# A change to a kernel

A Trainium2 kernel in Tile. Each change is traced through the code before it is run; then its result is given, and at the end why.

## The inputs

From the reference program:

~~~python
D_MODEL = 1024
BATCH = 1
SEQ = 256
DEPTH = 2
N_A = DEPTH // 2
N_B = DEPTH - N_A
H_A = 16
NOPE_A = 64
ROPE_A = 32
V_A = 64
Q_LORA = 768
KV_LORA = 256
WIDTH_A = H_A * V_A
QBLOCK = 128
H_B = 16
HD_B = 64
WIDTH_B = H_B * HD_B
MOBA_BLOCK = 256
MOBA_TOPK = 3
QCHUNK = 8
THETA = 10000.0
LN_EPS = 1e-5
RMS_EPS = 1e-6
ALPHA = (2 * DEPTH) ** 0.25
BETA = (8 * DEPTH) ** (-0.25)
DEPTH_2 = 1
EPS = 1e-6
GRID_W = 64
D_MIX = D_MODEL
GLA_HEADS = 4
GLA_DK = 64
GLA_DV = 128
GLA_KEY_WIDTH = GLA_HEADS * GLA_DK
GLA_WIDTH = GLA_HEADS * GLA_DV
GLA_GATE_RANK = 16
GLA_GATE_NORM = 16.0
GLA_CHUNK = 64
ATT_HEADS = 8
ATT_KV_HEADS = 2
ATT_HEAD_DIM = 64
ATT_WIDTH = ATT_HEADS * ATT_HEAD_DIM
ATT_KV_WIDTH = ATT_KV_HEADS * ATT_HEAD_DIM
Q_BLOCK = 128
ROPE_THETA = 10000.0
N_GROUPS = 8
EXPERTS_PER_GROUP = 8
N_EXPERTS = N_GROUPS * EXPERTS_PER_GROUP
TOP_K = 2
D_EXPERT = 512
MOE_BLOCK = 128
D_IN = 2336
_drawn_inputs = setup_inputs
def setup_inputs(seed=0):
    out = dict(first_inputs(seed))
    for name, value in second_inputs(seed + 1).items():
        if name != "x":
            out[name + "_2"] = value
    return out
def setup_inputs(seed=0):
    import zlib
    import numpy as np
    out = dict(_drawn_inputs(seed))
    spreads = {}
    factors = {'mla_q_norm': 8.0,
     'mla_kv_norm': 8.0,
     'gla_up_fwd_bias_2': 3.324,
     'gla_up_bwd_bias_2': 2.951,
     'gla_out_gain_2': 6.815,
     'q_norm_gain_2': 3.028,
     'k_norm_gain_2': 4.171,
     'att_out_gain_2': 3.177,
     'norm2_gain_2': 2.891,
     'b_group_2': 6.954,
     'b_expert_2': 8.0,
     'final_gain_2': 2.834}
    for name, (base, spread) in spreads.items():
        noise = np.random.default_rng([zlib.crc32(name.encode()), seed]).standard_normal(out[name].shape)
        drawn = base * np.exp(spread * noise) if base else spread * noise
        out[name] = __import__('jax').numpy.asarray(drawn.astype(out[name].dtype))
    for name, factor in factors.items():
        out[name] = (out[name] * factor).astype(out[name].dtype)
    return out
~~~

## The kernel

This version passes the check below. Parts that the changes do not touch are left out, as marked.

~~~python
import math
from contextlib import ExitStack
import numpy as np
import concourse.bass as bass
import concourse.tile as tile
from concourse import mybir
from concourse.bass import ds
F32 = mybir.dt.float32
F32R = mybir.dt.float32r
BF = mybir.dt.bfloat16
I32 = mybir.dt.int32
AF = mybir.ActivationFunctionType
OP = mybir.AluOpType
AX = mybir.AxisListType
PSUM = bass.MemoryType.PSUM
SP = mybir.EngineType.SP
T = 256
D = 1024
ALPHA = 4.0 ** 0.25
LN_EPS = 1e-5
EPS = 1e-6
NEG = -1.0e30
N_EXPERTS = 64
CAP = 32
MAX_EXTRA = 16
RING = 8
RING_ORDER = (3, 5, 2, 4, 7, 1, 0, 6)
NPAIR = RING // 2
NDOWN = 3
NSPLIT = 4
LAST_DOWN = ((0, 3072), (3072, 4096))
def _layout(entries):
    off, table = 0, {}
    for name, n in entries:
        table[name] = (off, n)
        off += n
    return table, off
CA, CA_N = _layout([("mask", 128), ("cosA", 64), ("sinA", 64), ("cosB", 128), ("sinB", 128)])
CC, CC_N = _layout([("M1f", 128), ("M1b", 128), ("M3f", 128), ("M3b", 128), ("M4f", 128), ("M4b", 128),
                    ("chunk", 2), ("mf", 128), ("mb", 128), ("C1", 128), ("C2", 128)])
CM, CM_N = _layout([("strict", 128), ("iota32", 32), ("w64", 64), ("w8", 8), ("u64", 64), ("eid", 64)])
def _consts():
    f = np.float32
    t = np.arange(T, dtype=f)
    def tok(a):
        return a.reshape(2, 128, -1).transpose(1, 0, 2).reshape(128, -1)
    def rope(dim):
        inv = f(10000.0) ** (-np.arange(0, dim, 2, dtype=f) / f(dim))
        ang = t[:, None] * inv[None, :]
        c, s = np.cos(ang), np.sin(ang)
        return tok(np.concatenate([c, c], 1)), tok(np.concatenate([-s, s], 1))
    p = np.arange(128)
    a = np.zeros((128, CA_N), f)
    def put(dst, table, name, v):
        o, n = table[name]
        dst[:, o:o + n] = v
# ... lines 57 to 77 left out
    col = np.tile(np.arange(64), 4).astype(f)
# ... lines 79 to 93 left out
def block_kernel(tc, x, xt, w_in_a, w_ga_a, w_uq, w_ukv, w_o_a, w_moba, w_o_b, ln, cols, w_in_c, w_zk, up_aug,
# ... lines 95 to 97 left out
    V, S, G, PE = nc.vector, nc.scalar, nc.gpsimd, nc.tensor
    dma = nc.sync.dma_start
    ctx = ExitStack()
    def pool(name, bufs, **kw):
        return tc.tile_pool(name=name, bufs=bufs, reuse_waits="tile", **kw)
# ... lines 103 to 105 left out
    def cst(t, table, name, a=0, b=None):
        o, n = table[name]
        return t[:, o + a:o + (n if b is None else b)]
    idle, owner, wanted = list(range(RING)), {}, []
    def raw_slot(dtype=F32):
        i = idle.pop(0 if not wanted else idle.index(wanted.pop(0)))
        s = ring[i].tile([128, 4096], dtype, name="w")
        owner[id(s)] = (i, s)
        return s
    def give(*views):
        for v in views:
            idle.append(owner.pop(id(v))[0])
    def arena_of(s):
        off = [0]
        def take(n, parts=128):
            o = off[0]
            off[0] += n
            assert off[0] <= s.shape[-1]
            return s[:parts, o:o + n]
        owner[id(take)] = (owner.pop(id(s))[0], take) if id(s) in owner else None
        return take
    def arena(dtype=F32):
        return arena_of(raw_slot(dtype))
    rot = {}
    def set_rot(name, views):
        rot[name] = [list(views), 0]
    def turn_of(name):
        r = rot[name]
        r[1] += 1
        return r[0][(r[1] - 1) % len(r[0])]
    def slot(kt, n):
        s = raw_slot()
        v = s[:, :kt * n].rearrange("p (k n) -> p k n", k=kt)
        owner[id(v)] = (owner.pop(id(s))[0], v)
        return v
    def row_bcast(ap, n, off=0):
        return bass.AP(tensor=ap.tensor, offset=ap.offset + off, ap=[[0, 128], [1, n]])
    def dump(name, ap):
        if dbg is not None and name in dbg:
            dma(dbg[name], ap)
# ... lines 146 to 149 left out
    ident = keep.tile([128, 128], F32, name="ident")
    cols_t = keep.tile([128, 40], F32, name="cols_t")
    ones_b = keep.tile([128, 128], BF, name="ones_b")
    res = keep.tile([128, 2, D], F32, name="res")
    cm = keep.tile([128, CM_N], F32, name="cm")
    strict_b = keep.tile([128, 128], BF, name="strict_b")
    io = keep.tile([128, 32], F32, name="io")
    ca = keep.tile([128, CA_N], F32, name="ca")
    ident_b = fk.tile([128, 128], BF, name="ident_b")
    mask_b = fk.tile([128, 128], BF, name="mask_b")
    ones_f = fk.tile([128, 1], F32, name="ones_f")
    V.memset(ones_f, 1.0)
    G.memset(ones_b, 1.0)
    def route_consts():
        dma(cm, cst_m)
        G.tensor_copy(strict_b, cst(cm, CM, "strict"))
        G.tensor_scalar(io, cst(cm, CM, "iota32"), -1000.0, None, op0=OP.add)
    gq_col, gkv_col, g1_col = cols_t[:, 0:6], cols_t[:, 6:8], cols_t[:, 8:16]
    gmix_col, g2_col, g2n_col = cols_t[:, 16:24], cols_t[:, 24:32], cols_t[:, 32:40]
    def rsqrt(pool, dst, src, n):
        t = pool.tile([128, 24], F32, name="rs_t")[:, :n]
        V.tensor_scalar(dst.bitcast(I32), src.bitcast(I32), -0.5, float(0x5F1FFFF9), op0=OP.mult, op1=OP.add)
        c = 0.375 * 0.703952253
        V.tensor_tensor(t, dst, dst, OP.mult)
        V.scalar_tensor_tensor(t, t, -c, src, op0=OP.mult, op1=OP.mult)
        V.scalar_tensor_tensor(dst, t, c * 2.38924456, dst, op0=OP.add, op1=OP.mult)
        V.tensor_tensor(t, dst, dst, OP.mult)
        V.scalar_tensor_tensor(t, t, 64.0 / 9.0, src, op0=OP.mult, op1=OP.mult)
        V.scalar_tensor_tensor(t, t, -10.0 / 3.0, t, op0=OP.add, op1=OP.mult)
        V.scalar_tensor_tensor(dst, t, 5.0, dst, op0=OP.add, op1=OP.mult)
    small = front.enter_context(pool("small", 5))
    ps = front.enter_context(pool("ps", 2, space=PSUM))
    def split_w(w, kt, nn, lo_on=(V,), room=None):
        per = min(kt, max(1, 1024 // nn))
        parts = []
        for k0 in range(0, kt, per):
            n = min(per, kt - k0)
            hi, lo = ((wsp.tile([128, 1024], F32R, name=nm)[:, :n * nn] if room is None else room[i](n * nn))
                      .rearrange("p (k n) -> p k n", k=n) for i, nm in enumerate(("wh", "wl")))
            S.activation(hi, w[:, k0:k0 + n, :], AF.Copy)
            lo_on[len(parts) // per % len(lo_on)].tensor_tensor(lo, w[:, k0:k0 + n, :], hi.bitcast(F32), OP.subtract)
            parts += [(hi[:, i, :], lo[:, i, :]) for i in range(n)]
        return parts
    def new_acc(n, tag="acc"):
        return ps.tile([128, 512], F32, name=tag)[:, :n]
    def mm3(acc, xt, t, parts, k0=0, k1=None):
        xh, xl = xt
        last = len(parts) - 1
        for k in range(k0, last + 1 if k1 is None else k1):
            wh, wl = parts[k]
            a = xh[:, k, t * 128:(t + 1) * 128]
            b = xl[:, k, t * 128:(t + 1) * 128]
            PE.matmul(acc, a, wh, start=k == 0, stop=False)
            PE.matmul(acc, a, wl, start=False, stop=False)
            PE.matmul(acc, b, wh, start=False, stop=k == last)
    def new_xt():
        return (xtp.tile([128, 8, T], F32R, name="xth"), xtp.tile([128, 8, T], F32R, name="xtl"))
    def arena_xt():
        a = arena(F32R)
        return tuple(a(2048).rearrange("p (k t) -> p k t", k=8) for _ in range(2)), a
    def flip_split(src, xt, k0, nk, t, scale=1.0, colscale=None, tag="tp"):
        hi, lo = xt
        sl = slice(t * 128, (t + 1) * 128)
        for j0 in range(0, nk, 4):
            n = min(4, nk - j0)
            pt = ps.tile([128, 512], F32, name=tag).rearrange("p (a b) -> p a b", a=4)
            for j in range(n):
                PE.transpose(pt[:, j, :], src[:, (j0 + j) * 128:(j0 + j + 1) * 128], ident)
            if colscale is None:
                h = hi[:, k0 + j0:k0 + j0 + n, sl]
# ... lines 220 to 232 left out
    def silu2(dst, acc, half=0.5):
        n = acc.shape[-1]
        th = turn_of("th")[:, :n]
        S.activation(th, acc, AF.Tanh, scale=half)
        V.scalar_tensor_tensor(dst, th, 1.0, acc, op0=OP.add, op1=OP.mult)
    flip_n = [0]
    def evac(dst, src):
        flip_n[0] += 1
        if flip_n[0] % 2:
            S.activation(dst, src, AF.Copy)
        else:
            V.tensor_copy(dst, src)
    def attend(n, groups, sums, causal):
        scs = []
        for items, _ in groups:
            m = len(items)
            sc = ps.tile([128, 512], F32, name="sc")[:, :m * n].rearrange("p (m n) -> p m n", m=m)
            if causal:
                PE.matmul(sc[:, :, n - 128:], ident_b, mask_b[:, None, :].to_broadcast([128, m, 128]), start=True, stop=False,
                          skip_group_check=True)
            scs.append(sc)
# ... lines 254 to 259 left out
    def weigh(n, sc, items, scale, sums):
        m = len(items)
        mx = small.tile([128, 4], F32, name="mx")[:, :m]
        nb = small.tile([128, 4], F32, name="nb")[:, :m]
# ... lines 264 to 274 left out
        pt = ps.tile([128, 4, 128], F32, name="tp")
        for j in range(m):
            for c in range(kt):
                PE.transpose(pt[:, j * kt + c, :], p[:, j, c * 128:(c + 1) * 128], ident)
        pT = turn_of("pT").rearrange("p (a b) -> p a b", a=4)
        evac(pT[:, :m * kt, :], pt[:, :m * kt, :])
# ... lines 281 to 283 left out
    def rope(x3, cos, sin, h, half):
        t1 = turn_of("rp")[:, :h * 2 * half].rearrange("p (h d) -> p h d", h=h)
        t2 = turn_of("rp")[:, :h * 2 * half].rearrange("p (h d) -> p h d", h=h)
        cb = cos[:, None, :].to_broadcast([128, h, 2 * half])
        G.tensor_tensor(t1, x3, cb, OP.mult)
        for a, b in ((0, half), (half, 0)):
            G.tensor_tensor(t2[:, :, a:a + half], x3[:, :, b:b + half],
                            sin[:, None, a:a + half].to_broadcast([128, h, half]), OP.mult)
        G.tensor_tensor(x3, t1, t2, OP.add)
    lnw = [None]
    def load_ln(layer):
        if lnw[0] is not None:
            give(lnw[0])
        s = raw_slot()
        dma(s[:, 0:D], row_bcast(ln, D, layer * D))
        dma(s[:, D:2 * D], row_bcast(ln, D, (2 + layer) * D))
        lnw[0] = s
    ln_st = {}
    def add_resid(acc, t, c, stats):
        z = res[:, t, c * 512:(c + 1) * 512]
        V.scalar_tensor_tensor(z, z, ALPHA, acc, op0=OP.mult, op1=OP.add)
        if c == 0:
            ln_st[t] = small.tile([128, 2, 6], F32, name="bst")
        V.bn_stats(ln_st[t][:, c, :], z)
    def layer_norm(t, after_half):
        mv = small.tile([128, 2], F32, name="mv")
        V.bn_aggr(mv, ln_st[t])
        ve = small.tile([128, 1], F32, name="ve")
        V.tensor_scalar(ve, mv[:, 1:2], 1.0, LN_EPS, op0=OP.mult, op1=OP.add)
        r = small.tile([128, 1], F32, name="lnr")
        rsqrt(small, r, ve, 1)
        for c in range(2):
            sl = slice(c * 512, (c + 1) * 512)
            z = res[:, t, sl]
            V.scalar_tensor_tensor(z, z, mv[:, 0:1], lnw[0][:, sl], op0=OP.subtract, op1=OP.mult)
            V.scalar_tensor_tensor(z, z, r, lnw[0][:, D + c * 512:D + (c + 1) * 512], op0=OP.mult, op1=OP.add)
            after_half(t, c)
    def load_out(w_dram):
        return [load(w_dram, c, 8, 512) for c in range(2)]
    def out_proj(ws, oT, done_chunk, done_tile):
        room = arena(F32R), arena(F32R)
        parts = [split_w(ws[0], 8, 512), split_w(ws[1], 8, 512, room=room)]
        give(*ws)
        for t in range(2):
            for c in range(2):
                acc = new_acc(512)
                mm3(acc, oT, t, parts[c])
                done_chunk(acc, t, c)
            done_tile(t)
        give(*room)
    gate2 = fk.tile([128, 2, D], F32, name="gate2")
    xraw, win = raw_slot(), [slot(8, 512), slot(8, 512)]
    xr = xraw[:, :2048].rearrange("p (k t) -> p k t", k=8)
    for c in (1, 0):
# ... lines 338 to 341 left out
        if c:
            dma(cols_t, cols)
    dma(ident, cst_i)
    dma(ca, cst_a)
    wukv = slot(2, 2048)
# ... lines 347 to 352 left out
    give(xraw)
    G.tensor_copy(ident_b, ident)
    G.tensor_copy(mask_b, cst(ca, CA, "mask"))
    (cqh, cql), cq_room = arena_xt()
# ... lines 357 to 361 left out
    for c in (1, 0):
# ... lines 363 to 365 left out
        for k, (wh, wl) in enumerate(parts):
            for f4 in range(4):
                fs = slice(f4 * 128, (f4 + 1) * 128)
                o = accs[f4 // 2][:, f4 % 2, :]
                PE.matmul(o, wh[:, fs], xT[0][:, k, :], start=k == 0 and f4 % 2 == 0, stop=False, skip_group_check=True)
                PE.matmul(o, wh[:, fs], xT[1][:, k, :], start=False, stop=False, skip_group_check=True)
                PE.matmul(o, wl[:, fs], xT[0][:, k, :], start=False, stop=k == 7 and f4 % 2 == 1, skip_group_check=True)
        for f4 in range(4):
            f = c * 4 + f4
# ... lines 375 to 385 left out
    def load(w_dram, c, kt, n):
        w = slot(kt, n)
        dma(w, w_dram[c].rearrange("p (k n) -> p k n", k=kt))
        return w
    def load_gate(c):
        return load(w_ga_a, c, 8, 352)
    def load_uq(g):
        return load(w_uq, g, 6, 384)
# ... lines 394 to 408 left out
    for t in range(2):
        dma(res[:, t, :], x[t * 128:(t + 1) * 128, :])
    gate_chunk(0, gw[0])
    ssp = ps.tile([128, 512], F32, name="pv")
# ... lines 413 to 415 left out
    ms = small.tile([128, 4], F32, name="ms")
    V.tensor_scalar(ms[:, 0:2], ssp[:, 0:2], 1.0 / 768, EPS, op0=OP.mult, op1=OP.add)
    V.tensor_scalar(ms[:, 2:4], ssp[:, 2:4], 1.0 / 256, EPS, op0=OP.mult, op1=OP.add)
    rA = fk.tile([128, 4], F32, name="rA")
    rsqrt(small, rA, ms, 4)
    sA = fk.tile([128, 2], F32, name="sA")
# ... lines 422 to 425 left out
    def finish_group(g, t, pv, sums):
        rs = small.tile([128, 4], F32, name="rs")
        V.reciprocal(rs, sums)
        gs = gate2[:, t, g * 256:(g + 1) * 256].rearrange("p (h d) -> p h d", h=4)
        G.tensor_tensor(gs, gs, rs[:, :, None].to_broadcast([128, 4, 64]), OP.mult)
        V.tensor_tensor(gs, pv.rearrange("p (h d) -> p h d", h=4), gs, OP.mult)
        flip_split(gate2[:, t, g * 256:(g + 1) * 256], oT, 2 * g, 2, t, scale=0.5)
# ... lines 433 to 441 left out
    for g in range(4):
# ... lines 443 to 473 left out
        for t in range(2):
            for src, dst in ((ktok, kT), (qtok, qT)):
                pt = ps.tile([128, 4, 128], F32, name="tp")
                for h in range(4):
                    PE.transpose(pt[0:96, h, :], src[t][:, h, :], ident)
                evac(dst[0:96, :, t * 128:(t + 1) * 128], pt[0:96])
        for t in range(2):
            n = 128 * (t + 1)
            sums = small.tile([128, 4], F32, name="sums")
            pv = ps.tile([128, 512], F32, name="pv")[:, 0:256]
            def item(h):
                return (qT[0:96, h, t * 128:(t + 1) * 128], kT[0:96, h, 0:n], [vtok[c][:, h, :] for c in range(t + 1)],
                        pv[:, h * 64:(h + 1) * 64], h)
# ... lines 487 to 493 left out
    def load_moba(g):
        return load(w_moba, 2 * g, 8, 512), load(w_moba, 2 * g + 1, 8, 512)
    def to_x1T(t, c):
        if x1T[0] is None:
            x1T[0] = new_xt()
        flip_split(res[:, t, c * 512:(c + 1) * 512], x1T[0], 4 * c, 4, t)
    moba_w = {0: load_moba(0)}
    out_proj(wo, oT, lambda acc, t, c: add_resid(acc, t, c, None), lambda t: layer_norm(t, to_x1T))
    give(oT_room)
    dump("x1", res)
    xB = x1T[0]
    oT, oT_room = arena_xt()
# ... lines 506 to 516 left out
    for g in range(4):
# ... lines 518 to 543 left out
        for t in range(2):
            for src, dst in ((ktok, kT), (qtok, qT)):
                pt = ps.tile([128, 4, 128], F32, name="tp")
                for j in range(2):
                    PE.transpose(pt[:, j, :], src[t][:, 2 * j:2 * j + 2, :], ident)
                evac(dst[:, 0:2, t * 128:(t + 1) * 128], pt[:, 0:2, :])
        for t in range(2):
            n = 128 * (t + 1)
            sums = small.tile([128, 4], F32, name="sums")
            pv = ps.tile([128, 512], F32, name="pv")[:, 0:256]
# ... lines 554 to 568 left out
    def to_uT(t, c):
        if uT[0] is None:
            uT[0] = new_xt()
        flip_split(res[:, t, c * 512:(c + 1) * 512], uT[0], 4 * c, 4, t, colscale=g1_col)
    wzk, wqk = load(w_zk, 0, 8, 288), load(w_in_c, 0, 8, 512)
    out_proj(wo, oT, lambda acc, t, c: add_resid(acc, t, c, None), lambda t: layer_norm(t, to_uT))
    give(oT_room, lnw[0])
    dump("x2", res)
    if dbg is not None and "h" not in dbg and "Y" not in dbg and "full" not in dbg:
        front.close()
# ... lines 579 to 598 left out
    r1 = fk.tile([128, 3, 2], F32, name="r1")
    ss1 = fk.tile([128, 2, 2], F32, name="ss1")
    for t in range(2):
        for c in range(2):
            jk = turn_of("jk")
            S.activation(jk, res[:, t, c * 512:(c + 1) * 512], AF.Square, accum_out=ss1[:, t, c:c + 1])
        ms1 = small.tile([128, 1], F32, name="ms1")
        V.tensor_tensor(ms1, ss1[:, t, 0:1], ss1[:, t, 1:2], OP.add)
# ... lines 607 to 610 left out
    def proj_c(w, done, lo_on=(V,)):
        n = w.shape[-1]
        parts = split_w(w, 8, n, lo_on)
        give(w)
        for t in range(2):
            acc = new_acc(n)
            mm3(acc, uT[0], t, parts)
            done(acc, t, r1[:, 0, t:t + 1])
    gg2 = fk.tile([128, 2, 512], F32, name="gg2")
# ... lines 620 to 630 left out
    ssa = fk.tile([128, 2, 10], F32, name="ssa")
    rqk = fk.tile([128, 2, 10], F32, name="rqk")
    sqa = fk.tile([128, 2, 8], F32, name="sqa")
# ... lines 634 to 645 left out
    def turn(x3, n, u, t):
        t2 = turn_of("tu").rearrange("p (h d) -> p h d", h=8)[:, :n]
        t24 = t2.rearrange("p h (i two) -> p h i two", two=2)
        x4 = x3.rearrange("p h (i two) -> p h i two", two=2)
        w2 = tab[:, u, t, 1, :].rearrange("p (i two) -> p i two", two=2)
        for a, b in ((0, 1), (1, 0)):
            G.tensor_tensor(t24[:, :, :, a], x4[:, :, :, b], w2[:, None, :, a].to_broadcast([128, n, 32]), OP.mult)
        t1 = turn_of("tu").rearrange("p (h d) -> p h d", h=8)[:, :n]
        V.tensor_tensor(t1, x3, tab[:, u, t, None, 0, :].to_broadcast([128, n, 64]), OP.mult)
        V.tensor_tensor(x3, t1, t2, OP.add)
    def heads_ready(x3, n, i0, t, r):
        sqt = turn_of("jk").rearrange("p (h d) -> p h d", h=8)[:, :n]
        S.activation(sqt, x3, AF.Square)
        V.tensor_reduce(ssa[:, t, i0:i0 + n], sqt, axis=AX.X, op=OP.add)
        V.tensor_scalar(ssa[:, t, i0:i0 + n], ssa[:, t, i0:i0 + n], 1.0 / 64, EPS, op0=OP.mult, op1=OP.add)
        rsqrt(small, rqk[:, t, i0:i0 + n], ssa[:, t, i0:i0 + n], n)
    def done_aq(acc, t, r):
        x3 = aq[:, t]
        S.activation(x3, acc.rearrange("p (h d) -> p h d", h=8), AF.Copy, scale=r)
        heads_ready(x3, 8, 0, t, r)
        V.tensor_scalar(sqa[:, t, :], rqk[:, t, 0:8], 0.125, None, op0=OP.mult)
        turn(x3, 8, 0, t)
        pt = ps.tile([128, 4, 128], F32, name="tp")
        for j in range(4):
            PE.transpose(pt[:, j, :], x3[:, 2 * j:2 * j + 2, :], ident)
        evac(qTa[:, :, t * 128:(t + 1) * 128], pt)
    def done_akv(acc, t, r):
# ... lines 673 to 680 left out
        pt = ps.tile([128, 4, 128], F32, name="tp")
        for j in range(2):
            PE.transpose(pt[:, j, :], kd[:, j], ident)
        evac(kTa[:, 0:2, t * 128:(t + 1) * 128], pt[:, 0:2, :])
    def done_zk(acc, t, r):
        S.activation(ztok[:, t, :, 0:16], acc[:, 0:32].rearrange("p (d n) -> p d n", d=2), AF.Copy, scale=r)
        pt = ps.tile([128, 4, 128], F32, name="tp")
        for d in range(2):
            PE.transpose(pt[0:17, d, :], ztok[:, t, d, :], ident)
        V.tensor_copy(zT[:, :, t * 128:(t + 1) * 128], pt[0:17, 0:2, :])
        done_akv(acc[:, 32:288], t, r)
# ... lines 692 to 694 left out
    dp = ps.tile([128, 512], F32, name="pv")[:, 0:16].rearrange("p (h n) -> p h n", h=4)
    for t in range(2):
        zp = ps.tile([128, 512], F32, name="sc")
# ... lines 698 to 713 left out
    for t in range(2):
        for nm in ("M1", "M3", "M4"):
            bp = ps.tile([128, 512], F32, name="sc")
# ... lines 717 to 725 left out
    def done_qk(acc, t, r):
        S.activation(gqk[:, t, 0:256], acc[:, 0:256], AF.Copy, scale=r1[:, 1, t:t + 1])
        V.tensor_scalar(gqk[:, t, 256:512], acc[:, 256:512], r, None, op0=OP.mult)
# ... lines 729 to 737 left out
    for t in range(2):
# ... lines 739 to 746 left out
        pt = ps.tile([128, 4, 128], F32, name="tp")
        for h in range(4):
            PE.transpose(pt[:, h, :], q4[:, h], ident)
        evac(q4T[:, :, t * 128:(t + 1) * 128], pt)
        for r in range(2):
            rr = slice(r * 64, r * 64 + 64)
            kp = ps.tile([128, 512], F32, name="pv" if r else "sc").rearrange("p (h v) -> p h v", h=4)
# ... lines 754 to 769 left out
    sso = fk.tile([128, 2, 4], F32, name="sso")
    ro = fk.tile([128, 2, 4], F32, name="ro")
    for t in range(2):
        eT = {}
        for nm, sg, off in (("qe", 1.0, 0), ("ke", -1.0, 256)):
# ... lines 775 to 777 left out
            pt = ps.tile([128, 4, 128], F32, name="tp")
            for i in range(4):
                PE.transpose(pt[:, i, :], e_[:, i * 128:(i + 1) * 128], ident)
            eT[nm] = a3v[t * 4 + (2 if nm == "qe" else 3)].rearrange("p (a b) -> p a b", a=4)
            evac(eT[nm], pt)
        scm = []
        for p_ in range(2):
            pp = slice(p_ * 64, p_ * 64 + 64)
            sc = ps.tile([128, 512], F32, name="sc").rearrange("p (d j c) -> p d j c", d=2, j=2)
            for d in range(2):
                for j in range(2):
                    PE.matmul(sc[:, d, j, :], eT["ke"][pp, d * 2 + j, :], eT["qe"][pp, d * 2 + j, :], start=True, stop=True)
            m_ = a4t[:, 3072 + p_ * 512:3584 + p_ * 512].rearrange("p (d j c) -> p d j c", d=2, j=2)
            G.memset(m_, 0.0)
            for d in range(2):
                V.copy_predicated(m_[:, d], mi[:, d:d + 1, :].to_broadcast([128, 2, 128]), sc[:, d])
            scm.append(m_)
        op = ps.tile([128, 512], F32, name="pv").rearrange("p (h v) -> p h v", h=4)
        for h in range(4):
            j, p_ = divmod(h, 2)
            for d in range(2):
                PE.matmul(op[:, h, :], scm[p_][:, d, j, :], gv[:, t, h * 128:(h + 1) * 128],
                          start=h == 0 and d == 0, stop=False, skip_group_check=True)
        for h in range(4):
            for r in range(2):
                n = 2 * t + r
                PE.matmul(op[r * 64:r * 64 + 64, h, :], q4T[:, h, n * 64:(n + 1) * 64], st[n][:, h, :],
                          start=False, stop=h == 3, skip_group_check=True)
        for h in range(4):
            jk = turn_of("jk")[:, 0:128]
            S.activation(jk, op[:, h, :], AF.Square, accum_out=sso[:, t, h:h + 1])
        V.tensor_copy(mix[:, t, 0:512].rearrange("p (h v) -> p h v", h=4), op)
        V.tensor_scalar(sso[:, t, :], sso[:, t, :], 1.0 / 128, EPS, op0=OP.mult, op1=OP.add)
        rsqrt(small, ro[:, t, :], sso[:, t, :], 4)
        V.tensor_scalar(ro[:, t, :], ro[:, t, :], r1[:, 2, t:t + 1], None, op0=OP.mult)
    give(a1, a2, a3, a4)
    proj_c(waq, done_aq)
    wanted[:] = [6]
    wo = [load(w_out, 0, 8, 512)]
    ssm = fk.tile([128, 2], F32, name="ssm")
    rm = fk.tile([128, 2], F32, name="rm")
    def gqa(t):
        sums = small.tile([128, 8], F32, name="sums8")
        pv = ps.tile([128, 512], F32, name="pv")
        for kvh in range(2):
            groups = []
            for par in range(2):
                pp = slice(par * 64, par * 64 + 64)
                items = []
                for j in range(2):
                    h = 4 * kvh + 2 * j + par
                    items.append((qTa[pp, h // 2, t * 128:(t + 1) * 128], kTa[pp, kvh, :],
                                  [av[:, c, kvh, :] for c in range(2)], pv[:, h * 64:(h + 1) * 64], h))
                h0 = 4 * kvh + par
                groups.append((items, sqa[:, t, h0:h0 + 3:2]))
            attend(T, groups, sums, False)
        rs = small.tile([128, 8], F32, name="rs8")
        V.reciprocal(rs, sums)
        o_ = mix[:, t, 512:1024]
        V.tensor_tensor(o_.rearrange("p (h d) -> p h d", h=8), pv.rearrange("p (h d) -> p h d", h=8),
                        rs[:, :, None].to_broadcast([128, 8, 64]), OP.mult)
        jk = turn_of("jk")
        S.activation(jk, o_, AF.Square, accum_out=ssm[:, t:t + 1])
        V.tensor_scalar(ssm[:, t:t + 1], ssm[:, t:t + 1], 1.0 / 512, EPS, op0=OP.mult, op1=OP.add)
        rsqrt(small, rm[:, t:t + 1], ssm[:, t:t + 1], 1)
        V.tensor_scalar(o_, o_, rm[:, t:t + 1], None, op0=OP.mult)
    gqa(0)
    gqa(1)
    proj_c(wg, lambda acc, t, r: silu2(gg2[:, t], acc, r1[:, 2, t:t + 1]))
    wanted[:] = [0]
    wo.append(load(w_out, 1, 8, 512))
    mixT = new_xt()
    wo_parts = [split_w(w, 8, 512) for w in wo]
    give(*wo)
    for t in range(2):
        g4 = gg2[:, t].rearrange("p (h v) -> p h v", h=4)
        m4 = mix[:, t, 0:512].rearrange("p (h v) -> p h v", h=4)
        G.tensor_tensor(m4, m4, ro[:, t, :, None].to_broadcast([128, 4, 128]), OP.mult)
        V.tensor_tensor(m4, m4, g4, OP.mult)
        flip_split(mix[:, t, 0:512], mixT, 0, 4, t, colscale=gmix_col, tag="acc")
    dump("mix", mix)
    set_rot("hT", [mix[:, 0, 0:512], mix[:, 1, 0:512]])
    set_rot("jk", [mix[:, 0, 512:1024]])
    ssh = fk.tile([128, 2, 2], F32, name="ssh")
    r2 = keep.tile([128, 2], F32, name="r2")
    L = keep.tile([128, 2, 72], F32, name="L")
    wrt = fk.tile([128, 8, 72], F32, name="wrt")
    dma(wrt, w_rt)
    brt = fk.tile([128, 72], F32, name="brt")
    dma(brt, row_bcast(b_rt, 72))
    lps = {}
    def add_h(acc, t, c):
        hsl = res[:, t, c * 512:(c + 1) * 512]
        V.tensor_tensor(hsl, acc, hsl, OP.add)
        jk = turn_of("jk")
        S.activation(jk, hsl, AF.Square, accum_out=ssh[:, t, c:c + 1])
        pt = ps.tile([128, 4, 128], F32, name="tp")
        for j in range(4):
            PE.transpose(pt[:, j, :], hsl[:, j * 128:(j + 1) * 128], ident)
        hT = turn_of("hT").rearrange("p (a b) -> p a b", a=4)
        V.tensor_tensor(hT, pt, g2n_col[:, 4 * c:4 * c + 4, None].to_broadcast([128, 4, 128]), OP.mult)
        if c == 0:
            lps[t] = ps.tile([128, 512], F32, name="pv")[:, 0:72]
        for j in range(4):
            PE.matmul(lps[t], hT[:, j, :], wrt[:, 4 * c + j, :], start=c == 0 and j == 0, stop=c == 1 and j == 3)
        if c == 1:
            ms = small.tile([128, 1], F32, name="ms1")
            V.tensor_tensor(ms, ssh[:, t, 0:1], ssh[:, t, 1:2], OP.add)
            V.tensor_scalar(ms, ms, 1.0 / D, EPS, op0=OP.mult, op1=OP.add)
            rsqrt(small, r2[:, t:t + 1], ms, 1)
            V.scalar_tensor_tensor(L[:, t, :], lps[t], r2[:, t:t + 1], brt, op0=OP.mult, op1=OP.add)
    for c in range(2):
        accs = [new_acc(512) for _ in range(2)]
        for t in range(2):
            mm3(accs[t], mixT, t, wo_parts[c], 0, 4)
        for t in range(2):
            if c == 0:
                flip_split(mix[:, t, 512:1024], mixT, 4, 4, t, colscale=gmix_col)
            mm3(accs[t], mixT, t, wo_parts[c], 4)
            add_h(accs[t], t, c)
    w8, w64 = cst(cm, CM, "w8"), cst(cm, CM, "w64")
    early = arena_of(keep.tile([128, CA_N], F32, name="ca"))
    def tiny(n, name):
        return early(2 * n).rearrange("p (t n) -> p t n", t=2)
    gex, gse, m12, oh0, oh1 = tiny(8, "gex"), tiny(1, "gse"), tiny(2, "m12"), tiny(64, "oh0"), tiny(64, "oh1")
    gmx, eq, wm, e64, ngm = tiny(1, "gmx"), tiny(8, "eq"), tiny(3, "wm"), tiny(64, "e64"), tiny(1, "ngm")
    ex, den, gts = tiny(1, "ex"), tiny(1, "den"), tiny(2, "gts")
    Eb = keep.tile([128, 2, 64], BF, name="Eb")
    def choose(t):
        gl, el, g_, e_, o0, o1 = L[:, t, 0:8], L[:, t, 8:72], eq[:, t], e64[:, t], oh0[:, t], oh1[:, t]
        V.tensor_reduce(gmx[:, t], gl, axis=AX.X, op=OP.max)
        V.scalar_tensor_tensor(g_, gl, gmx[:, t], w8, op0=OP.is_equal, op1=OP.mult)
        V.tensor_reduce(wm[:, t, 0:1], g_, axis=AX.X, op=OP.max)
        V.tensor_scalar(g_, g_, wm[:, t, 0:1], NEG, op0=OP.not_equal, op1=OP.mult)
        V.tensor_tensor(e_.rearrange("p (g e) -> p g e", g=8), el.rearrange("p (g e) -> p g e", g=8),
                        g_[:, :, None].to_broadcast([128, 8, 8]), OP.add)
        V.tensor_reduce(m12[:, t, 0:1], e_, axis=AX.X, op=OP.max)
        V.scalar_tensor_tensor(o0, e_, m12[:, t, 0:1], w64, op0=OP.is_equal, op1=OP.mult)
        V.tensor_reduce(wm[:, t, 1:2], o0, axis=AX.X, op=OP.max)
        V.tensor_scalar(o0, o0, wm[:, t, 1:2], None, op0=OP.is_equal)
        V.scalar_tensor_tensor(e_, o0, 2.0 * NEG, e_, op0=OP.mult, op1=OP.add)
        V.tensor_reduce(m12[:, t, 1:2], e_, axis=AX.X, op=OP.max)
        V.scalar_tensor_tensor(o1, e_, m12[:, t, 1:2], w64, op0=OP.is_equal, op1=OP.mult)
        V.tensor_reduce(wm[:, t, 2:3], o1, axis=AX.X, op=OP.max)
        V.tensor_scalar(o1, o1, wm[:, t, 2:3], None, op0=OP.is_equal)
        V.tensor_tensor(Eb[:, t], o0, o1, OP.add)
    def gate_sums(t):
        G.tensor_scalar(ngm[:, t], gmx[:, t], -1.0, None, op0=OP.mult)
        S.activation(gex[:, t], L[:, t, 0:8], AF.Exp, bias=ngm[:, t], accum_out=gse[:, t])
    choose(0)
    give(b1, b2)
    dump("h", res)
    front.close()
    rings.close()
    if dbg is not None and "Y" not in dbg and "full" not in dbg:
        ctx.close()
        return
    moe = ExitStack()
    if dbg is not None:
        tc.print_pool_usage_by_space(bass.MemoryType.SB)
    pairs = [moe.enter_context(pool(f"pair{i}", 1)) for i in range(NPAIR)]
    downs = moe.enter_context(pool("downs", NDOWN))
    pm = moe.enter_context(pool("pm", 1))
    pw = moe.enter_context(pool("pw", 2))
    yp = moe.enter_context(pool("yp", 1, space=PSUM))
    pq_ = moe.enter_context(pool("pq", 1, space=PSUM))
    n_pair = [0]
    def next_pair():
        i = n_pair[0] % NPAIR
        n_pair[0] += 1
        return pairs[i].tile([128, 8192], F32, name="wa")
    def load_gu(sel, n=1):
        wa = next_pair()
        for i in range(n):
            for u0 in ((0, 4096) if n > 1 else (0,)):
                m = 4096 // n if n > 1 else 8192
                dma(wa[:, u0 + i * m:u0 + (i + 1) * m], w_gu[sel][:, u0 + i * m:u0 + (i + 1) * m])
        return wa.rearrange("p (u k n) -> p u k n", u=2, k=8)
    def load_down(sel, pieces=((0, 4096),)):
        wd = downs.tile([128, 4096], F32, name="wd")
        for a, b in pieces:
            dma(wd[:, a:b], w_down[sel][:, a:b])
        return wd.rearrange("p (c k n) -> p c k n", c=4, k=4)
    hk = [res[:, t, :].rearrange("q (p k) -> q k p", k=8) for t in range(2)]
    Gm = pm.tile([128, 2, 64], F32, name="Gm")
    rk = pm.tile([128, 2, 64], F32, name="rk")
    rank = pm.tile([128, 3, 64], F32, name="rank")
    Y = [yp.tile([128, 2, 2, 256], F32, name=f"Y{h}") for h in range(2)]
    rp = pq_.tile([128, 512], F32, name="mt")[:, 0:192].rearrange("p (t e) -> p t e", t=3)
    def gates():
        for t in range(2):
            gate_sums(t)
            S.activation(ex[:, t], m12[:, t, 0:1], AF.Exp, scale=-1.0, bias=m12[:, t, 1:2])
            V.scalar_tensor_tensor(den[:, t], ex[:, t], 1.0, gse[:, t], op0=OP.add, op1=OP.mult)
            V.reciprocal(gts[:, t, 0:1], den[:, t])
            V.tensor_tensor(gts[:, t, 1:2], gts[:, t, 0:1], ex[:, t], OP.mult)
            V.tensor_scalar(Gm[:, t], oh0[:, t], gts[:, t, 0:1], None, op0=OP.mult)
            V.scalar_tensor_tensor(Gm[:, t], oh1[:, t], gts[:, t, 1:2], Gm[:, t], op0=OP.mult, op1=OP.add)
    def seed():
        for t in range(2):
            for c in range(4):
                PE.matmul(Y[c // 2][:, c % 2, t, :], ident, res[:, t, :].rearrange("p (c j n) -> p j c n", c=4, j=4)[:, c], start=t == 0, stop=False,
                          skip_group_check=True)
    def slots_of(Sg, Sr, g, t):
        V.tensor_tensor(Sg[:, t], rk[:, t, g * 4:(g + 1) * 4, None].to_broadcast([128, 4, 32]),
                        io[:, None, :].to_broadcast([128, 4, 32]), OP.is_equal)
        if cap < CAP:
            V.memset(Sg[:, t, :, cap:], 0.0)
        V.tensor_scalar(Sr[:, t], Sg[:, t].rearrange("p e s -> p (e s)"), r2[:, t:t + 1], None, op0=OP.mult)
    def first_group():
        Sg, Sr = pw.tile([128, 2, 4, 32], F32, name="Sg"), pw.tile([128, 2, 128], F32, name="Sr", bufs=1)
        xg = pw.tile([128, 8, 128], F32, name="xg", bufs=1)
        gp = pq_.tile([128, 512], F32, name="ga")[:, 0:256].rearrange("p (k n) -> p k n", k=8)
        for t in range(2):
            if t == 1:
                choose(1)
                PE.matmul(rp[:, 1, :], strict_b, Eb[:, 1, :], start=False, stop=False, skip_group_check=True)
                PE.matmul(rp[:, 2, :], ones_b, Eb[:, 1, :], start=False, stop=True, skip_group_check=True)
            else:
                PE.matmul(rp[:, 0, :], strict_b, Eb[:, 0, :], start=True, stop=False, skip_group_check=True)
                for u in (1, 2):
                    PE.matmul(rp[:, u, :], ones_b, Eb[:, 0, :], start=False, stop=False, skip_group_check=True)
            V.scalar_tensor_tensor(rk[:, t], Eb[:, t], -1000.0, rp[:, t, :], op0=OP.mult, op1=OP.add)
            slots_of(Sg, Sr, 0, t)
            for k in range(8):
                PE.matmul(gp[:, k, :], hk[t][:, k, :], Sr[:, t, 0:32], start=t == 0 and k == 0, stop=t == 1 and k == 7,
                          skip_group_check=True)
        V.tensor_tensor(xg[:, :, 0:32], gp, g2_col[:, :, None].to_broadcast([128, 8, 32]), OP.mult)
        V.tensor_copy(rank, rp)
        def others():
            seed()
            gather(Sr[:, :, 32:128], xg[:, :, 32:128])
        return (xg, Sg), others
    nov = pm.tile([128, 64], F32, name="nov")
    ntot = pm.tile([128, 1], F32, name="ntot")
    ntot_i = pm.tile([1, 1], I32, name="ntot_i")
    def count_extra():
        V.tensor_scalar(nov, rank[:, 2, :], float(cap), None, op0=OP.is_gt)
        for m in range(cap + CAP, T, CAP):
            V.scalar_tensor_tensor(nov, rank[:, 2, :], float(m), nov, op0=OP.is_gt, op1=OP.add)
        V.tensor_reduce(ntot, nov, axis=AX.X, op=OP.add)
        V.tensor_copy(ntot_i, ntot[0:1, :])
    def gather(Sx, xg):
        n = Sx.shape[-1]
        for k0 in (0, 4):
            gp = pq_.tile([128, 4, 128], F32, name="ga")[:, :, :n]
            for k in range(4):
                for t in range(2):
                    PE.matmul(gp[:, k, :], hk[t][:, k0 + k, :], Sx[:, t, :], start=t == 0, stop=t == 1)
            V.tensor_tensor(xg[:, k0:k0 + 4, :], gp, g2_col[:, k0:k0 + 4, None].to_broadcast([128, 4, n]), OP.mult)
        return xg
    def expert(xg, SG, wa, wd, last, between=None):
        gu = pq_.tile([128, 512], F32, name="gu")[:, 0:256].rearrange("p (u n) -> p u n", u=2)
        for k in range(8):
            for j in range(4):
                PE.matmul(gu[32 * j:32 * j + 32], xg[:, k, :], wa[:, :, k, j * 128:(j + 1) * 128],
                          start=k == 0, stop=k == 7)
        if between is not None:
            between()
        mt = pq_.tile([128, 512], F32, name="mt")
        for t in range(2):
            PE.transpose(mt[:, t * 128:128 + t * 128], SG[:, t, :], ident)
        sgt = pw.tile([128, 256], F32, name="sgt")
        V.tensor_copy(sgt, mt[:, 0:256])
        th = pw.tile([128, 128], F32, name="eth")
        S.activation(th, gu[:, 0, :], AF.Tanh, scale=0.5)
        V.scalar_tensor_tensor(th, th, 1.0, gu[:, 0, :], op0=OP.add, op1=OP.mult)
        V.tensor_tensor(th, th, gu[:, 1, :], OP.mult)
        hT = pw.tile([128, 128], F32, name="hT")
        V.transpose(hT, th.rearrange("p (q c) -> p c q", c=4))
        dn = pq_.tile([128, 512], F32, name="dn")[:, 0:256]
        ys = pw.tile([128, 256], F32, name="ys")
        for c in ((slice(0, 3), slice(3, 4)) if last else (slice(0, 4),)):
            n = slice(64 * c.start, 64 * c.stop)
            for k in range(4):
                for j in range(4):
                    PE.matmul(dn[32 * j:32 * j + 32, n], hT[:, k * 32:(k + 1) * 32], wd[:, c, k, 64 * j:64 * j + 64],
                              start=k == 0, stop=k == 3, skip_group_check=last)
            S.activation(ys[:, n], dn[:, n], AF.Copy, scale=0.5)
            for t in range(2):
                for j in range(4):
                    PE.matmul(Y[j // 2][:, j % 2, t, n], sgt[32 * j:32 * j + 32, t * 128:(t + 1) * 128], ys[32 * j:32 * j + 32, n],
                              start=False, stop=last and t == 1, skip_group_check=True)
    def group(g):
        Sg = pw.tile([128, 2, 4, 32], F32, name="Sg")
        Sr = pw.tile([128, 2, 128], F32, name="Sr", bufs=1)
        for t in range(2):
            slots_of(Sg, Sr, g, t)
        return gather(Sr, pw.tile([128, 8, 128], F32, name="xg", bufs=1)), Sg
    def weighted(Sg, e):
        SG = pw.tile([128, 2, 128], F32, name="SG")
        for t in range(2):
            V.tensor_scalar(SG[:, t].rearrange("p (c s) -> p c s", c=4),
                            Sg[:, t, e % 4, None, :].to_broadcast([128, 4, 32]), Gm[:, t, e:e + 1], None, op0=OP.mult)
        return SG
    def extra_blocks(nb):
        with tc.If(nb > 0):
            nmax = 64 if cap < CAP else MAX_EXTRA
            xpair, room = next_pair(), arena_of(next_pair())
            tp_ = pq_.tile([128, 512], F32, name="mt")
            PE.transpose(tp_[0:64, 0:128], nov, ident)
            novc = room(128, 64)
            V.tensor_copy(novc, tp_[0:64, 0:128])
            ob_p = pq_.tile([128, 512], F32, name="mt")[:, 0:64]
            PE.matmul(ob_p, novc, cst(cm, CM, "u64")[0:64, :], start=True, stop=True)
            ob = room(64)
            V.tensor_copy(ob, ob_p)
            os_ = room(128).rearrange("p (t e) -> p t e", t=2)
            V.scalar_tensor_tensor(os_, ob[:, None, :].to_broadcast([128, 2, 64]), float(CAP), rank[:, 0:2, :],
                                   op0=OP.mult, op1=OP.add)
            ok = room(128).rearrange("p (t e) -> p t e", t=2)
            V.scalar_tensor_tensor(ok, rank[:, 0:2, :], float(cap), Eb, op0=OP.is_ge, op1=OP.mult)
            V.scalar_tensor_tensor(os_, os_, 100000.0 - cap, ok, op0=OP.add, op1=OP.mult)
            V.tensor_scalar(os_, os_, -100000.0, None, op0=OP.add)
            exf = room(64)
            cmp_ = room(64)
            eend = room(64)
            V.tensor_tensor(eend, ob, nov, OP.add)
            exi = room(64, 1).bitcast(I32)
            for b in range(nmax):
                V.tensor_scalar(cmp_, eend, float(b), 0.0, op0=OP.is_le, op1=OP.add, accum_out=exf[:, b:b + 1])
            V.tensor_scalar(exf[:, 0:nmax], exf[:, 0:nmax], 63.0, None, op0=OP.min)
            V.tensor_copy(exi[:, 0:nmax], exf[0:1, 0:nmax])
            cur = room(32)
            V.tensor_copy(cur, cst(cm, CM, "iota32"))
            Sx = room(64).rearrange("p (t s) -> p t s", t=2)
            SGx = room(256).rearrange("p (t c s) -> p t c s", t=2, c=4)
            eq_ = room(1024).rearrange("p (a b) -> p a b", a=16)
            xgx = room(256).rearrange("p (k n) -> p k n", k=8)
            with tc.For_i(0, nb, 1) as i:
                ex = nc.values_load(exi[0:1, ds(i, 1)], engines=[SP], min_val=0, max_val=63)
                dma(xpair, w_gu[ds(ex, 1)].rearrange("e p f -> (e p) f"))
                wa = xpair.rearrange("p (u k n) -> p u k n", u=2, k=8)
                wd = downs.tile([128, 4096], F32, name="wd")
                dma(wd, w_down[ds(ex, 1)].rearrange("e p f -> (e p) f"))
                wd = wd.rearrange("p (c k n) -> p c k n", c=4, k=4)
                for t in range(2):
                    for s0 in (0, 16):
                        V.tensor_tensor(eq_, os_[:, t:t + 1, :].to_broadcast([128, 16, 64]),
                                        cur[:, s0:s0 + 16, None].to_broadcast([128, 16, 64]), OP.is_equal)
                        V.tensor_reduce(Sx[:, t, s0:s0 + 16], eq_, axis=AX.X, op=OP.add)
                        V.tensor_tensor(eq_, eq_, Gm[:, t:t + 1, :].to_broadcast([128, 16, 64]), OP.mult)
                        V.tensor_reduce(SGx[:, t, 0, s0:s0 + 16], eq_, axis=AX.X, op=OP.add)
                    V.tensor_copy(SGx[:, t, 1:4, :], SGx[:, t, 0:1, :].to_broadcast([128, 3, 32]))
                    V.tensor_scalar(Sx[:, t], Sx[:, t], r2[:, t:t + 1], None, op0=OP.mult)
                V.tensor_scalar(cur, cur, float(CAP), None, op0=OP.add)
                xg = gather(Sx, xgx)
                expert(xg, SGx.rearrange("p t c s -> p t (c s)"), wa, wd, False)
    nxt, others = first_group()
    gates()
    dump("Gm", Gm)
    wa = {0: load_gu(0)}
    for e in range(N_EXPERTS):
        if e + 1 < N_EXPERTS:
            wa[e + 1] = load_gu(e + 1, 2 if e + 2 == N_EXPERTS else 1)
        else:
            take = arena_of(next_pair())
            fg, ot = take(D), [take(D) for _ in range(2)]
            dma(fg, row_bcast(final_gain, D))
        wd = load_down(e, LAST_DOWN if e + 1 == N_EXPERTS else ((0, 4096),))
        if e % 4 == 0:
            xg, Sg = nxt
        expert(xg[:, :, (e % 4) * 32:(e % 4 + 1) * 32], weighted(Sg, e), wa.pop(e), wd, e == N_EXPERTS - 1,
               None if e else others)
        if e == 0:
            count_extra()
        if e % 4 == 0 and e + 4 < N_EXPERTS:
            nxt = group(e // 4 + 1)
        if e == 8:
            n_extra = nc.values_load(ntot_i[0:1, 0:1], min_val=0, max_val=512 // 8 if cap < CAP else MAX_EXTRA)
    extra_blocks(n_extra)
    ssf, rf, rt = (pm.tile([128, n], F32, name=nm) for n, nm in ((4, "ssf"), (2, "rf"), (2, "rt")))
    jf = take(1024)
    for t in range(2):
        for h in range(2):
            b = slice(2 - 2 * h, 4 - 2 * h)
            S.activation(jf[:, h * 512:h * 512 + 512].rearrange("p (j n) -> p j n", j=2), Y[h][:, :, t, :], AF.Square,
                         accum_out=ssf[:, 2 * t + h:2 * t + h + 1])
            V.tensor_tensor(ot[t].rearrange("p (c j n) -> p j c n", c=4, j=4)[:, b],
                            Y[1 - h][:, :, t, :].rearrange("p j (c n) -> p j c n", c=4),
                            fg.rearrange("p (c j n) -> p j c n", c=4, j=4)[:, b], OP.mult)
    V.tensor_reduce(rf, ssf.rearrange("p (t h) -> p t h", t=2), axis=AX.X, op=OP.add)
    V.tensor_scalar(rf, rf, 1.0 / D, EPS, op0=OP.mult, op1=OP.add)
    rsqrt(pw, rt, rf, 2)
    for t in range(2):
        V.tensor_scalar(ot[t][:, 0:512], ot[t][:, 0:512], rt[:, t:t + 1], None, op0=OP.mult)
        dma(out[t * 128:(t + 1) * 128, 0:512], ot[t][:, 0:512])
        S.activation(ot[t][:, 512:D], ot[t][:, 512:D], AF.Copy, scale=rt[:, t:t + 1])
        S.dma_start(out[t * 128:(t + 1) * 128, 512:D], ot[t][:, 512:D])
    moe.close()
    ctx.close()
_ORDER = ["x", "xt", "w_in_a", "w_ga_a", "w_uq", "w_ukv", "w_o_a", "w_moba", "w_o_b", "ln", "cols", "w_in_c", "w_zk", "up_aug",
          "qk_gain", "w_out", "w_rt", "b_rt", "w_gu", "w_down", "final_gain", "cst_i", "cst_a", "cst_c", "cst_m"]
def layout(inputs):
    i = {k: np.asarray(v) for k, v in inputs.items()}
    cat = np.concatenate
    def col(v):
        return v.reshape(-1, 128).T
    def tiled(w, n):
        return w.reshape(w.shape[0] // 128, 128, -1, n).transpose(2, 1, 0, 3).reshape(w.shape[1] // n, 128, -1)
    a = {}
    a["x"] = i["x"][0]
    a["xt"] = tiled(i["x"][0].T, T)[0]
    w = i["mla_w_in"][0]
    a["w_in_a"], a["w_ga_a"] = tiled(w[:, :1024], 512), tiled(w[:, 1024:], 352)
    a["w_uq"] = tiled(i["mla_w_uq"][0], 384)
    a["w_ukv"] = tiled(i["mla_w_ukv"][0], 2048)
    a["w_o_a"] = tiled(i["mla_w_o"][0], 512)
    parts = [w[:, u * D + g * 256:u * D + (g + 1) * 256] for g in range(4) for u in range(2)
             for w in (i["moba_w_kv"], i["moba_w_in"][0])]
    a["w_moba"] = tiled(cat(parts, axis=1), 512)
    a["w_o_b"] = tiled(i["moba_w_o"][0], 512)
    a["ln"] = cat([i["ln_g"].reshape(-1), i["ln_b"].reshape(-1)])
    a["cols"] = cat([col(i["mla_q_norm"][0]), col(i["mla_kv_norm"][0]), col(i["norm1_gain_2"][0]),
                     np.repeat(i["gla_out_gain_2"][0][:, None], 4, axis=1), col(i["att_out_gain_2"][0]),
                     i["norm2_gain_2"][0].reshape(128, 8), col(i["norm2_gain_2"][0])], axis=1)
    w = i["w_in_2"][0]
    a["w_in_c"] = tiled(cat([w[:, 0:512], w[:, 512:1024], w[:, 1568:2080], w[:, 1024:1536]], axis=1), 512)
    a["w_zk"] = tiled(cat([w[:, 1536:1568], w[:, 2080:2336]], axis=1), 288)
    a["up_aug"] = np.stack([cat([i["gla_up_fwd_2"][0], i["gla_up_fwd_bias_2"]]),
                            cat([i["gla_up_bwd_2"][0], i["gla_up_bwd_bias_2"]])], axis=1)
    a["qk_gain"] = cat([i["q_norm_gain_2"][0], i["k_norm_gain_2"][0]])
    a["w_out"] = tiled(i["w_out_2"][0], 512)
    a["w_rt"] = cat([i["w_group_2"][0], i["w_expert_2"][0]], axis=1).reshape(8, 128, 72).transpose(1, 0, 2)
    a["b_rt"] = cat([i["b_group_2"][0], i["b_expert_2"][0]])
    a["w_gu"] = np.stack([i[n][0].reshape(N_EXPERTS, 128, 4096) for n in ("w_gate_2", "w_up_2")], axis=2).reshape(N_EXPERTS, 128, 8192)
    a["w_down"] = i["w_down_2"][0].reshape(N_EXPERTS, 128, 4, 4, 256).transpose(0, 1, 3, 2, 4).reshape(N_EXPERTS, 128, 4096)
    a["final_gain"] = i["final_gain_2"]
    a["cst_i"], a["cst_a"], a["cst_c"], a["cst_m"] = _consts()
    return {k: np.ascontiguousarray(a[k]) for k in _ORDER}
def kernel(**inputs):
    import concourse.bacc as bacc
    from concourse.bass_utils import run_bass_kernel_spmd
    arrays = layout(inputs)
    nc = bacc.Bacc("TRN2", target_bir_lowering=False, num_devices=1)
    args, feed = [], {}
    for name in _ORDER:
        a = arrays[name]
        feed[f"in_{name}_dram"] = a
        args.append(nc.dram_tensor(f"in_{name}_dram", a.shape, mybir.dt.from_np(a.dtype), kind="ExternalInput").ap())
    args.append(nc.dram_tensor("out_0_dram", (T, D), F32, kind="ExternalOutput").ap())
    with tile.TileContext(nc) as tc:
        block_kernel(tc, *args)
    r = run_bass_kernel_spmd(nc, [feed], core_ids=[0])
    return r.results[0]["out_0_dram"].reshape(1, T, D)
~~~

## The check

Each version is built for the chip and then run in the instruction-level simulator with its race detector on. The run must end, and the outputs must be finite and agree with the reference within bounds. A version can fail by a data race, a semaphore race, a deadlock, NaN or inf, wrong values, a read of memory that it has not written, or a refusal by the build. The simulator fills memory that was never written with NaN and refuses most reads of bytes that still belong to an earlier tile. Tile gives a tile its slot at its first write; tiles of one tag take their slots in the order in which the code first writes them, while other ready work may be reordered; a deadlock over slots is found when the kernel is built. The race detector takes semaphore waits and drains, with what follows from them, as order. Queue order serves between TensorE's matmuls and transposes, except in the row-tile case below; on another engine it does not order a compute instruction's write after an earlier compute instruction's read, whatever the distance. It also counts as data races, when nothing orders them, two engines on one PSUM bank and 32-partition quadrant, reads included; two matmuls from different row tiles of one tiling mode into one bank and quadrant; and two Pool instructions in which different Q7 cores both read or both write the same 16 partitions, the cores being counted from each operand's start partition. A wait on an engine's compute instruction covers its earlier compute instructions. Most reads of SBUF or PSUM bytes last written under another tensor's name are refused, padding included.

## Change 1, to the kernel above

~~~diff
--- before.py
+++ after.py
@@ -974,9 +974,11 @@
             V.tensor_scalar(Gm[:, t], oh0[:, t], gts[:, t, 0:1], None, op0=OP.mult)
             V.scalar_tensor_tensor(Gm[:, t], oh1[:, t], gts[:, t, 1:2], Gm[:, t], op0=OP.mult, op1=OP.add)
     def seed():
+        diag = pw.tile([128, 8, 128], F32, name="xg", bufs=1)[:, 0, :]
+        G.tensor_copy(diag, ident)
         for t in range(2):
             for c in range(4):
-                PE.matmul(Y[c // 2][:, c % 2, t, :], ident, res[:, t, :].rearrange("p (c j n) -> p j c n", c=4, j=4)[:, c], start=t == 0, stop=False,
+                PE.matmul(Y[c // 2][:, c % 2, t, :], diag, res[:, t, :].rearrange("p (c j n) -> p j c n", c=4, j=4)[:, c], start=t == 0, stop=False,
                           skip_group_check=True)
     def slots_of(Sg, Sr, g, t):
         V.tensor_tensor(Sg[:, t], rk[:, t, g * 4:(g + 1) * 4, None].to_broadcast([128, 4, 32]),
@@ -1006,8 +1008,9 @@
         V.tensor_copy(rank, rp)
         def others():
             seed()
-            gather(Sr[:, :, 32:128], xg[:, :, 32:128])
-        return (xg, Sg), others
+            rest = pw.tile([128, 8, 128], F32, name="xg", bufs=1)
+            nxt[0] = gather(Sr, rest)
+        return [xg, Sg], others
     nov = pm.tile([128, 64], F32, name="nov")
     ntot = pm.tile([128, 1], F32, name="ntot")
     ntot_i = pm.tile([1, 1], I32, name="ntot_i")
@@ -1141,6 +1144,7 @@
                None if e else others)
         if e == 0:
             count_extra()
+            xg = nxt[0]
         if e % 4 == 0 and e + 4 < N_EXPERTS:
             nxt = group(e // 4 + 1)
         if e == 8:
~~~

### Trace

1. The diff, hunk by hunk.
   - `seed()` gains `diag`, the first 128x128 slice of a new `pw` tile of tag `xg` (`bufs=1`), written by `G.tensor_copy(diag, ident)`. The eight seed matmuls take `diag` instead of `ident` as stationary operand, with the same Y banks and flags.
   - `others()` makes a third tile of tag `xg`, `rest`. It gathers all 128 columns of `Sr` into it and stores it in `nxt[0]`. `first_group` now returns a list.
   - The expert loop at `e == 0` rebinds `xg = nxt[0]` before `group(1)`.

2. Python names. In `others`, `nxt[0] = ...` is an item assignment, so `nxt` is not local there. It resolves to the variable of `block_kernel` set by `nxt, others = first_group()`. `others` runs inside `expert` at e=0, when `nxt` is still the list. `xg, Sg = nxt` unpacks a list as well as a tuple. `nxt = group(1)` rebinds only after `xg = nxt[0]`. At e=4 the tuple from `group(1)` is unpacked as before.

3. Tag `xg` has one slot, and its first writers in code order are:
   - tile A: `V.tensor_tensor(xg[:, :, 0:32], ...)` in `first_group`;
   - tile B: the `G.tensor_copy` to `diag`;
   - tile C: `gather` into `rest`;
   - tile D: `gather` in `group(1)`.

   Is A read after B takes the slot? A's readers are the 32 matmuls of `gu[32 * j:32 * j + 32], xg[:, k, :]` at e=0, and these stand before `between()`. The old fill `xg[:, :, 32:128]` is gone. The rest of `expert` does not use `xg`, and e=1 takes C. So A's last access precedes B.

4. Can slot waits form a cycle? B waits for A's evacuation write and the expert 0 gate-up matmuls, which need only `wa[0]`, A and `gu`. C's first write waits for the eight seed matmuls, which need B, `res` and Y. None of these needs C. The `ga` slot (one bank) goes from `first_group`'s `gp` to C's k0=0 half, then its k0=4 half, then D. If the k0=0 gather matmuls reach the queue before the seed, PE still proceeds: the k0=4 half is merely not ready until V evacuates. D's write waits for experts 1 to 3 reading C, while D's code stands before them. Their gate-up matmuls use `gu` and C, and the later parts use `mt`, `dn`, `sgt`; none needs `ga` or D, so they run as ready work. `Sr` of `group(1)` waits for C's gather matmuls, which precede it. The chain A, B, C, D runs one way.

5. Ordering at each reuse. B's Pool write follows PE reads and a V write of A; C's V write follows PE reads of B. Every one is through a tile release that depends on all accessors, so it becomes a semaphore wait. PE's reads of `diag` depend on the Pool copy as a tracked read after write. The neighbouring Pool instructions in `gate_sums` touch `ngm` and `gmx`. Both operands of the copy start at partition 0, so core k keeps partitions 16k to 16k+15 throughout.

6. Legality of `diag`. The copy is SBUF to SBUF, fp32, [128,128]; the Trainium skill bars GpSimd from PSUM, and none is involved. The slice `[:, 0, :]` has unit step and 128 columns. A plain copy leaves zeros and ones exact, so the seed product is the same.

7. Written bytes. B is read only in its written 128 columns. C: `n = 128`, with k0=0 and k0=4 writing `xg[:, k0:k0+4, :]`, so all 8x128 elements are written before e=1 reads columns 32 to 63 (e=3: 96 to 127). `Sr` was filled for all 128 columns at both t by `slots_of(Sg, Sr, 0, t)`. `gp` is [128,4,128] fp32, 2048 bytes, one bank, as in `group`.

8. Values. C's columns 32 to 127 hold what the removed gather produced, multiplied by the same `g2_col`; columns 0 to 31 are recomputed and unread. Does the wider gather disturb accumulation? Each k runs t=0 with start and t=1 straight after, so a later start clears only bits of finished sums. Y is still started at t=0 in each of its four banks, and expert 0's Y matmuls come after `between()` in code and are tracked on the same tile.

9. Space: the slot shape is unchanged at [128,8,128], so nothing grows.

10. Weighing. The riskiest access is `G.tensor_copy(diag, ident)`, over the slot that expert 0 has just read; it is closed because the copy waits by semaphore for the release of tile A, whose last access is the gate-up loop before `between()`, while `xg = nxt[0]` moves later experts to C. `attend`, `flip_split` and the other partly hidden helpers do not bear on this. The forecast is a pass, with some lost overlap.

Verdict before the run: it passes the check (chance of passing: 91 in 100).

### Result

The version passed the check.

## Why change 1 passed

A near version read memory that it had not written, or went out of bounds:

~~~text
RuntimeError: Attempt to read data for sbuf tensor xg_4258 (id: 455) accessed memory that's potentially conflicting with
  - gate2_110 (line 334, 
~~~

From that version to this one:

~~~diff
--- before.py
+++ after.py
@@ -1145,4 +1145,5 @@
         if e == 0:
             count_extra()
+            xg = nxt[0]
         if e % 4 == 0 and e + 4 < N_EXPERTS:
             nxt = group(e // 4 + 1)
~~~

The easiest place to break is which tile of tag `xg` experts 1 to 3 read. `first_group` now fills only columns 0 to 31 of its own tile, with `V.tensor_tensor(xg[:, :, 0:32], ...)`. The call that filled `xg[:, :, 32:128]` is gone, and all eight 128-column rows go to `rest`, stored by `nxt[0] = gather(Sr, rest)`. Expert 0 needs columns 0 to 31 and reads them before `between()`. Experts 1 to 3 need columns 32 to 127, which exist only in `rest`. The line `xg = nxt[0]` at `e == 0` points them there, before `nxt = group(e // 4 + 1)` rebinds `nxt`.

The near version lacks exactly that line. The name `xg` then stays on the first tile, so experts 1 to 3 read columns that were never written under that tile. The message agrees: a read of `xg_4258` met bytes of `gate2_110`, a tile of the earlier pool `fk`, whose opening is among the left-out lines. The deciding rule is the check's: most reads of SBUF or PSUM bytes last written under another tensor's name are refused. The message names the tile but not the reading instruction, so the read is likely expert 1's gate-up matmul on columns 32 to 63.

With the line, the first tile's last reader is expert 0, so `diag` and then `rest` take the single slot in turn.

On a chip. No chip run of this version is shown, and a pass in the simulator leaves that open.

The trace in hindsight. The forecast was right. Step 2 decided it, with step 7: it followed `nxt[0]` through the `e == 0` rebinding and found all eight 128-column rows of the new tile written before expert 1 reads columns 32 to 63. Step 3's order of four tiles in one slot agrees with the code. The pass settles the open doubts for the simulator: the slot chain builds without a deadlock, and the seed through the Pool-written `diag` gives accepted values. No deciding step rested on left-out lines. The lost overlap that step 10 mentions is not measured by this result.

To carry over. When a change moves part of a tile's fill into a new tile of the same tag, check that every later reader's name is rebound to the new tile before its first read, and that the old tile's written columns cover what still reads it.
